# A change to a kernel

A Trainium2 kernel in raw Bass. Each change is traced through the code before it is run; then its result is given, and at the end why.

## The inputs

From the reference program:

~~~python
D_MODEL = 1024
BATCH = 1
SEQ = 512
DEPTH = 1
DEC_BATCH = 8
DEC_SEQ = 16
PAST_LEN = 512
CHUNK = 64
D_CONV = 1024
CONV_W = 3
N_RET_HEADS = 4
RET_DK = 256
RET_DV = 512
D_RET_QK = N_RET_HEADS * RET_DK
D_RET_V = N_RET_HEADS * RET_DV
D_FF = 2816
ROPE_BASE = 10000.0
LN_EPS = 1e-5
GN_EPS = 1e-6
ALPHA = (2 * DEPTH) ** 0.25
BETA = (8 * DEPTH) ** -0.25
SPLITS = (D_CONV, D_CONV, D_CONV, D_RET_QK, D_RET_QK, D_RET_V, D_RET_V, D_MODEL, D_MODEL)
D_IN = sum(SPLITS)
kernel_name = "hybrid_shortconv_retention_macaron_deepnorm_step"
_drawn_inputs = setup_inputs
def setup_inputs(seed: int = 0) -> dict:
    key = jax.random.key(seed)
    ks = jax.random.split(key, 24)
    f32 = jnp.float32
    def nrm(k, shape, scale):
        return jax.random.normal(k, shape, f32) * scale
    def gain(k):
        return 1.0 + nrm(k, (DEPTH, D_MODEL), 0.02)
    def bias(k):
        return nrm(k, (DEPTH, D_MODEL), 0.02)
    col_scale = jnp.concatenate([
        jnp.full((n,), BETA if i in (2, 5) else 1.0, f32) for i, n in enumerate(SPLITS)])
    return {
        "x_prompt": nrm(ks[0], (BATCH, SEQ, D_MODEL), 1.0),
        "x_sample": nrm(ks[1], (DEC_BATCH, DEC_SEQ, D_MODEL), 1.0),
        "cache_conv": nrm(ks[2], (DEPTH, DEC_BATCH, CONV_W - 1, D_CONV), 1.0),
        "state_ret": nrm(ks[3], (DEPTH, DEC_BATCH, N_RET_HEADS, RET_DK, RET_DV), 1.0),
        "ln1_g": gain(ks[4]),
        "ln1_b": bias(ks[5]),
        "ffn1_w_up": nrm(ks[6], (DEPTH, D_MODEL, 2 * D_FF), D_MODEL ** -0.5),
        "ffn1_w_down": nrm(ks[7], (DEPTH, D_FF, D_MODEL), BETA * D_FF ** -0.5),
        "w_in": nrm(ks[8], (DEPTH, D_MODEL, D_IN), D_MODEL ** -0.5) * col_scale,
        "conv_w": nrm(ks[9], (DEPTH, CONV_W, D_CONV), CONV_W ** -0.5),
        "w_conv_br": nrm(ks[10], (DEPTH, D_CONV, D_MODEL), BETA * D_CONV ** -0.5),
        "w_ret_br": nrm(ks[11], (DEPTH, D_RET_V, D_MODEL), BETA * D_RET_V ** -0.5),
        "w_out": nrm(ks[12], (DEPTH, D_MODEL, D_MODEL), BETA * D_MODEL ** -0.5),
        "ln2_g": gain(ks[13]),
        "ln2_b": bias(ks[14]),
        "ffn2_w_up": nrm(ks[15], (DEPTH, D_MODEL, 2 * D_FF), D_MODEL ** -0.5),
        "ffn2_w_down": nrm(ks[16], (DEPTH, D_FF, D_MODEL), BETA * D_FF ** -0.5),
        "ln3_g": gain(ks[17]),
        "ln3_b": bias(ks[18]),
    }
def setup_inputs(seed=0):
    import zlib
    import numpy as np
    out = dict(_drawn_inputs(seed))
    spreads = {}
    factors = {'ln2_g': 2.717, 'ln2_b': 2.836, 'ln3_g': 2.875, 'ln3_b': 2.903}
    for name, (base, spread) in spreads.items():
        noise = np.random.default_rng([zlib.crc32(name.encode()), seed]).standard_normal(out[name].shape)
        drawn = base * np.exp(spread * noise) if base else spread * noise
        out[name] = __import__('jax').numpy.asarray(drawn.astype(out[name].dtype))
    for name, factor in factors.items():
        out[name] = (out[name] * factor).astype(out[name].dtype)
    return out
~~~

## The kernel

This version passes the check below. Parts that the changes do not touch are left out, as marked.

~~~python
from contextlib import ExitStack
import concourse.bass as bass
import numpy as np
from concourse import mybir
D = 1024
NP, NS_, TS = 512, 8, 16
NT = NP + NS_ * TS
TT = NT // 128
PT = NP // 128
HALF = NT // 2
KT = D // 128
D_FF = 2816
# ... lines 13 to 15 left out
H, DK, DV = 4, 256, 512
# ... lines 17 to 26 left out
LEAD = 1
X_PIECES = [(half, range(k, k + 2)) for half in range(2) for k in range(0, KT, 2)]
NSPL = 3
FIRST_PARTS = [(0, (u,)) for u in range(4)] + [(j, us) for j in range(1, KT // 2) for us in ((0, 1, 2), (3,))]
FIRST_LOADS = [(0, 0, 2), (0, 2, 4)] + [(j, 0, 4) for j in range(1, KT // 2)]
# ... lines 32 to 38 left out
HEAD_BANKS = 62
# ... lines 40 to 77 left out
PROJECTIONS = [(what, j) for j, more in enumerate((("s0", "s1", "gc1"), ("s2", "s3", "gr1"), ("s4", "gc2", "gr2"),
# ... lines 79 to 84 left out
PROJ_BANKS = 2 * 4 + 3 * QUADS + 2 * TT * len(GROUPS) + 2 * TT + 2 * 4
HEADS_BANKS = PROJ_BANKS + 3 * len(PROJECTIONS) + 1 + 2 * 2 + 2 * KT
# ... lines 87 to 111 left out
    def __init__(self, at=0):
        self.at = at
# ... lines 114 to 117 left out
    def add(self, k=1):
        self.at += k
# ... lines 120 to 181 left out
def build_layer(nc, a):
# ... lines 183 to 185 left out
    with ctx:
# ... lines 187 to 206 left out
        ones = sb("ones", [128, HALF], f32r)
# ... lines 208 to 229 left out
        pu = Region(slab).take("pu", [128, 2, 3, HALF])
# ... lines 231 to 233 left out
        th, tl = fm.take("th", [128, 4, 4 * HALF], f32r), fm.take("tl", [128, 4, 4 * HALF], f32r)
        t32 = nc.alloc_sbuf_tensor_at("t32", [128, 4, 4 * HALF], f32, offset=fm.at - 4 * 16 * HALF)
# ... lines 236 to 241 left out
        x_first = Region(h_at).take("x_first", [128, 2, KT, HALF])
        ct = [nc.alloc_sbuf_tensor_at(f"ct{n}", [128, 4, NT], f32, offset=at + 4 * HALF)
              for n, at in enumerate((xh_at, xl_at))]
        def quad_tile(n):
            return ct[n][:, :, 0:HALF]
        pm = Region(h_at)
        ccbuf, cy = pm.take("ccbuf", [128, 4, HALF]), pm.take("cy", [128, 4, HALF])
        ctp = [pm.take(f"ctp{n}", [128, 4, HALF]) for n in range(2)]
# ... lines 250 to 259 left out
        ogh, ogl = om.take("ogh", [128, 4, NT], f32r), om.take("ogl", [128, 4, NT], f32r)
# ... lines 261 to 270 left out
        SC0 = [0, 512, 896, 1152, 1280]
# ... lines 272 to 275 left out
        on = Region(hm.at).take("on", [128, PT, DV])
# ... lines 277 to 279 left out
        sch, scl = hm.take("sch", [128, 1408], f32r), hm.take("scl", [128, 1408], f32r)
# ... lines 281 to 284 left out
        v4 = [sv.take(n, [128, DV], f32r) for n in ("v4h", "v4l")]
# ... lines 286 to 291 left out
        xt = Region(sums_at + 4 * 16 * HALF)
        xt.level_with(xh_at)
        t_at = [xt.at + 16 * HALF * n for n in range(4)]
# ... lines 295 to 309 left out
        def first_part(plain, beside, n):
            j, us = FIRST_PARTS[n]
            c = slice(256 * j, 256 * j + 256)
# ... lines 313 to 318 left out
        def load_of_part(n):
            j, us = FIRST_PARTS[n]
            return next(m for m, (i, u0, u1) in enumerate(FIRST_LOADS) if i == j and u0 <= us[0] < u1)
        ps = ctx.enter_context(nc.psum_tensor("ps", [128, 8, 512], f32))
# ... lines 323 to 336 left out
        psum_full, psum_free = sem("psum_full"), sem("psum_free")
# ... lines 338 to 357 left out
        head_ready = sem("head_ready")
        packed = sem("packed")
        keys_masked = sem("keys_masked")
        swish_sig_made, swish_made, swish_in, k4_made = (
            sem(n) for n in ("swish_sig_made", "swish_made", "swish_in", "k4_made"))
# ... lines 363 to 391 left out
        def pair(b):
            return ps[:, b:b + 2, 0:HALF]
# ... lines 394 to 397 left out
        def gated_parts(n):
            if n < 4:
                dp, pt = n // 2, n % 2
                dvs = slice(2 * dp, 2 * dp + 2)
# ... lines 402 to 404 left out
                return part(ogh), part(ogl), tmp, part(sg)
            return ogh[:, :, NP:NT], ogl[:, :, NP:NT], four(ogt[:, 0:512]), sg[:, :, NP:NT]
        U_V, U_K, U_SC, U_O0, U_OP, U_G = 0, 5, 10, 14, 15, 19
# ... lines 408 to 410 left out
        assert U_S0 + 8 == HEAD_BANKS
        def slot_free(engine, c):
# ... lines 413 to 416 left out
            elif c in FIRST_IN_DEAD:
                engine.wait_ge(psum_full, HEADS_BANKS + H * HEAD_BANKS)
            elif used_before(c):
                engine.wait_ge(chunk_used, used_before(c))
        def load_first(engine, n):
            j, u0, u1 = FIRST_LOADS[n]
            engine.dma_start(opening[:, j, u0:u1, :], a["opening"][j, :, u0:u1, :]).then_inc(first_loaded[n], 16)
        @block.sync
        def _(sync):
# ... lines 426 to 443 left out
            def load_x(n):
                half, ks = X_PIECES[n]
                f = slice(ks[0], ks[-1] + 1)
# ... lines 447 to 472 left out
                if not is_spilled(q):
                    return
                what, j = PROJECTIONS[q]
                if is_gate(q):
                    sync.wait_ge(gate_made, gates_made(q))
                    at = 2 * int(what[2])
                    dst = a["gate_c" if what[1] == "c" else "gate_r"][:, at:at + 2, :]
                elif is_swish(q):
                    sync.wait_ge(swish_made, swishes(q + 1))
                    (h0, m0), (h1, m1) = swish_tiles(int(what[1]))
                    dst = (a["swish"][h0, :, m0:m1 + 1, :] if h0 == h1 else
                           a["swish"][h0:h1 + 1, :, m0, :].rearrange("h p c -> p h c"))
                else:
                    sync.wait_ge(psum_free, PROJ_BANKS + 3 * (q + 1))
                    dst = a["qk"][j, "qk".index(what)]
                sync.dma_start(dst, tiles_of(ctp[q % 2])).then_inc(spilled[q % 2], 16)
            def projections():
                load(4)
                fourth = SECOND + FIRST_UNITS - 1
                sync.wait_ge(raw_loaded[slot_of(fourth)], 16 * loads_of_slot(fourth))
                sync.wait_ge(hi_loaded[slot_of(fourth)], 16 * high_loads_of_slot(fourth))
                for t0, t1 in ((0, EARLY), (EARLY, TT)):
                    sync.wait_ge(z_ready, t1)
                    sync.dma_start(a["z_scratch"][:, t0:t1, :], z[:, t0:t1, :]).then_inc(z_saved, 16)
                load(2)
                load_quad(1)
                load(1)
                sync.wait_ge(gate_made, 4)
                sync.dma_start(a["gate_c"][:, 0:2, :], yr[:, 0:2, :]).then_inc(gates_saved, 16)
                sync.dma_start(a["gate_r"][:, 0:2, :], yr[:, 2:4, :]).then_inc(gates_saved, 16)
                for q in range(1, len(PROJECTIONS)):
                    load_quad(1)
                    spill(q - 1)
                load(2)
                sync.wait_ge(conv_ready, KT)
                sync.wait_ge(gates_saved, 32)
                for p in range(2):
                    sync.wait_ge(spilled[p], 16 * spills(len(PROJECTIONS), p))
                for m in range(0, KT, 2):
                    sync.dma_start(yr[:, m:m + 2, :], a["gate_c"][:, m:m + 2, :]).then_inc(gate_c_in[m // 2], 16)
                sync.wait_ge(gate_made, GATES)
                sync.dma_start(a["gate_r"][:, 6:8, :], tiles_of(ccbuf)).then_inc(last_gates_saved, 16)
                load(KT - 3)
            def head_loads(i):
                load(HEAD_CHUNKS - 2)
                sync.wait_ge(psum_full, HEADS_BANKS + i * HEAD_BANKS + U_O0 + 1)
# ... lines 519 to 525 stand in the diff
            projections()
            for i in range(H - 1):
                head_loads(i)
                load(2)
            head_loads(H - 1)
            sync.wait_ge(last_gates_saved, 16)
            sync.wait_ge(mix_saved, 16 * 4)
            sync.wait_ge(psum_full, HEADS_BANKS + (H - 1) * HEAD_BANKS + U_T)
            for n in range(KT // 2):
                ms = slice(2 * n, 2 * n + 2)
                sync.dma_start(gate_r[:, ms, :], a["gate_r"][:, ms, :]).then_inc(gate_r_in[n], 16)
                sync.dma_start(mix[:, ms, :], a["mix"][:, ms, :]).then_inc(mix_in[n], 16)
                if n in (0, 2):
                    load(1)
            load(KT)
            sync.wait_ge(merged_ready, KT)
            for slot in range(4):
                sync.wait_ge(state_out[slot], 32 * H)
            load_quad(2)
            load_quad(2)
            ffn(1)
            for t in range(ADDED, TT - 1):
                sync.wait_ge(y_done, t - ADDED + 1)
                sync.dma_start(y_rows(t), y[:, t, :]).then_inc(y_out, 16)
            sync.wait_ge(y_done, TT - ADDED + 1)
            sync.dma_start(cols(1, 512, y_rows(TT - 1)), cols(1, 512, y[:, TT - 1, :])).then_inc(y_out, 16)
            assert (ck.at, qk.at) == (CHUNKS, sum(QUAD_COUNT))
        @block.gpsimd
        def _(pool):
            ck, hk, qk = Count(FIRST_HI), Count(FIRST_HI), Count()
            def high(n):
                while hk.at < min(n, CHUNKS):
                    c = hk.at
                    r = slot_of(c)
                    if c not in BY_ACT:
                        slot_free(pool, c)
                        pool.dma_start(w_hi(r), a["weights"][c]).then_inc(hi_loaded[r], 16)
                    hk.add()
            def low():
                c = ck.at
                high(c + 1)
                r = slot_of(c)
                pool.wait_ge(raw_loaded[r], 16 * loads_of_slot(c))
                if c in BY_ACT:
                    pool.wait_ge(hi_made, BY_ACT.index(c) + 1)
                else:
# ... lines 572 to 656 left out
        def _(pe):
# ... lines 658 to 665 left out
            def mm3(out, lhs, rhs, start, stop, adds=False):
                mm(out, lhs[1], rhs[0], start, False, adds)
                mm(out, lhs[0], rhs[1], False, False, adds)
                return mm(out, lhs[0], rhs[0], False, stop, adds)
            def bank(n=1):
                b = bk.at % 8
                if bk.past(8):
                    pe.wait_ge(psum_free, bk(n - 8))
                bk.add(n)
                return b
# ... lines 676 to 681 left out
            def idle_products(n, b):
                for _ in range(n):
                    mm(ps[:, b, 0:HALF], ones[:, 0:128], ones[:, :], True, True)
            def unit(w_of, x_hi, x_lo, kts, x_wait=None):
                b = bank(2)
                for half in range(2):
                    c = slice(half * HALF, (half + 1) * HALF)
                    for k in range(kts):
                        if x_wait:
                            x_wait(half, k)
                        last = mm3(ps[:, (b + half) % 8, 0:HALF], w_of(k), (x_hi[:, k, c], x_lo[:, k, c]),
                                   k == 0, k == kts - 1)
                    last.then_inc(psum_full, 1)
            def by_halves(own, w_ofs, x, kts, before_half, chunk_each=False, before_unit=None,
                          before_k=None):
                for half in range(2):
                    before_half(half)
                    c = slice(half * HALF, (half + 1) * HALF)
                    for u, w_of in enumerate(w_ofs):
                        if before_unit:
                            before_unit(half, u)
                        for k in range(kts):
                            if before_k:
                                before_k(half, u, k)
                            last = mm3(ps[:, (own + 2 * u) % 8 + half, 0:HALF], w_of(k),
                                       (x[0][:, k, c], x[1][:, k, c]), k == 0, k == kts - 1)
                        if half == 1:
                            last.then_inc(psum_full, 2)
                            owed[0] = chunk_each
# ... lines 711 to 714 left out
            def natural(n_chunks, l_hi, l_lo, before=None, led=None):
                b0 = bk.at - LEAD if led is not None else bk.at
                def product(s, k, t):
                    if k == 0:
                        bank()
                    tok, kk = slice(t * 128, (t + 1) * 128), k % 2
                    last = mm3(ps[:, (b0 + t) % 8, :], (l_hi[:, k, tok], l_lo[:, k, tok]),
                               (cols(kk, 512, w_hi(s)), cols(kk, 512, w_lo(s))),
                               k == 0, k == 2 * n_chunks - 1)
                    if k == 2 * n_chunks - 1:
                        last.then_inc(psum_full, 1)
# ... lines 726 to 734 left out
            def out_products():
                b0 = bk.at
                done = {}
                def product(s, half, k, t):
                    at = last_bank(t, half)
                    n = done[t, half] = done.get((t, half), 0) + 1
                    if n == 1:
                        pe.wait_ge(psum_free, b0 + at - 7)
                    tok, kk = slice(t * 128, (t + 1) * 128), k % 2
                    last = mm3(ps[:, (b0 + at) % 8, :], (xh[:, k, tok], xl[:, k, tok]),
                               (cols(kk, 512, w_hi(s)), cols(kk, 512, w_lo(s))), n == 1, n == KT)
                    if n == KT:
                        last.then_inc(psum_full, 1)
# ... lines 748 to 769 left out
            def last_products(b0, bank_of, freed):
                done = {(t, 0): 2 for t in range(LEAD)}
                def product(s, half, k, t):
                    n = done[t, half] = done.get((t, half), 0) + 1
                    if n == 1:
                        pe.wait_ge(psum_free, b0 + freed(t, half))
                    tok, kk = slice(t * 128, (t + 1) * 128), k % 2
                    last = mm3(ps[:, (b0 + bank_of(t, half)) % 8, :], (hh[:, k, tok], hl[:, k, tok]),
                               (cols(kk, 512, w_hi(s)), cols(kk, 512, w_lo(s))), n == 1, n == 4)
                    if n == 4:
                        last.then_inc(psum_full, 1)
# ... lines 781 to 823 left out
            def first_down():
                slots, b0 = [], bk.at
                def product(n, t, k):
                    tok = slice(t * 128, (t + 1) * 128)
                    last = mm3(ps[:, (b0 + n * TT + t) % 8, :], (hh[:, k, tok], hl[:, k, tok]),
                               (cols(k, 512, w_hi(slots[n])), cols(k, 512, w_lo(slots[n]))), k == 0, k == 1)
                    if k == 1:
                        last.then_inc(psum_full, 1)
                wide = [(0, t) for t in range(TT)] + [(1, t) for t in range(8 - TT)]
                for k in range(2):
                    pe.wait_ge(h_ready, hr(k + 1))
                    for n, t in wide:
                        if k == 0:
                            if t == 0:
                                slots.append(chunk())
                            bank()
# ... lines 840 to 842 left out
                for t in range(8 - TT, TT):
                    bank()
# ... lines 845 to 847 left out
            def lead_down():
                pe.wait_ge(h_ready, hr(2))
                s = chunk()
                for t in range(LEAD):
                    b, tok = bank(), slice(t * 128, (t + 1) * 128)
                    for kk in range(2):
                        mm3(ps[:, b, :], (hh[:, kk, tok], hl[:, kk, tok]),
                            (cols(kk, 512, w_hi(s)), cols(kk, 512, w_lo(s))), kk == 0, False)
                return s
            def product(bank_at, slot, x, start):
                for k in range(4):
                    last = mm3(ps[:, bank_at, 0:HALF], (cols(k, 128, wqh[:, slot, :]), cols(k, 128, wql[:, slot, :])),
                               (x[0][:, k, :], x[1][:, k, :]), start and k == 0, k == 3, adds=not start)
                return last
            first_half, second_half = slice(0, HALF), slice(HALF, NT)
# ... lines 863 to 867 left out
            def first_product(n):
                pe.wait_ge(quad_ready, operand(n, A11))
                roles[n] = bank_roles(bank(3))
                bk.add(banks_of(n) - 3)
                product(roles[n][0], SLOT[A11], b11, True).then_inc(chain_full, 1)
            def quad(n):
# ... lines 874 to 905 left out
                product(w, SLOT[S4], b22, False).then_inc(psum_full, banks_of(n))
                return led
            def opening_units():
                own = bk.at
                bk.add(2 * FIRST_UNITS)
                def products(u, half, k, passes):
                    w, x, c = (w_hi(slot_of(u)), w_lo(slot_of(u))), (xh, xl), slice(half * HALF, (half + 1) * HALF)
                    for w_part, x_part in passes:
                        last = mm(ps[:, (own + 2 * u + half) % 8, 0:HALF], cols(k, 128, w[w_part]),
                                  x[x_part][:, k, c], k == 0 and (w_part, x_part) == passes[0] and start[0],
                                  k == KT - 1 and (w_part, x_part) == (0, 0))
                    return last
# ... lines 918 to 921 left out
                for k in range(2):
                    products(0, 0, k, ((0, 0),))
                start[0] = False
                pe.wait_ge(first_low, 1)
                for k in range(2):
                    products(0, 0, k, ((1, 0),))
                start[0] = True
                pe.wait_ge(first_hi, 1)
                for k in range(2):
                    products(1, 0, k, ((0, 0),))
                start[0] = False
                pe.wait_ge(x_ready, 1)
                for k in range(2):
                    products(0, 0, k, ((0, 1),))
                pe.wait_ge(first_low, 2)
                for k in range(2):
                    products(1, 0, k, ((1, 0), (0, 1)))
                start[0] = True
                for n, (j, us) in enumerate(FIRST_PARTS):
# ... lines 941 to 944 left out
                    for u in us:
                        for k in range(2 * j, 2 * j + 2):
                            products(u, 0, k, all_three)
                for u in range(FIRST_UNITS):
                    ck.add()
                    for k in range(KT):
                        if u == 0 and k % 2 == 0:
                            pe.wait_ge(x_ready, KT // 2 + k // 2 + 1)
                        last = products(u, 1, k, all_three)
                    last.then_inc(psum_full, 2)
# ... lines 955 to 979 left out
            def to_T(pieces):
                for t, q in pieces:
                    b = bank()
# ... lines 983 to 988 left out
                    for k in range(4):
                        last = nc.tensor.transpose(cols(k, 128, ps[:, transposed_bank(b, t, q), :]),
                                                   cols(4 * q + k, 128, z[:, t, :]), ident[:, :])
                        if owed[0]:
                            owed[0] = False
                            last.then_inc(chunk_used, 1)
                    last.then_inc(psum_full, 1)
# ... lines 996 to 999 left out
            def first_units():
                own, kept = bk.at, (zr.at - EARLY) * 2
                used = []
                def products(u, half, k, which, start, stop):
                    s, c = used[u], slice(half * HALF, (half + 1) * HALF)
                    w_part, x_part = which
                    w_of, x_of = (w_hi(s), w_lo(s))[w_part], (xh, xl)[x_part]
                    return mm(ps[:, (own + 2 * u + half) % 8, 0:HALF], cols(k, 128, w_of), x_of[:, k, c], start, stop)
# ... lines 1008 to 1020 left out
                for q in range(2):
                    ks = range(4 * q, 4 * q + 4)
                    pe.wait_ge(x_high, kept + HIGHS_BEFORE[q])
                    for k in ks:
                        products(0, 0, k, (0, 0), k == 0, False)
# ... lines 1026 to 1028 left out
                    for k in ks:
                        products(0, 0, k, (0, 1), False, False)
                assert chunk() == s0
                for k in range(KT):
                    products(0, 0, k, (1, 0), False, k == KT - 1)
                for u in range(1, FIRST_UNITS - 1):
# ... lines 1035 to 1039 left out
                    for k in range(KT):
                        products(u, 0, k, (1, 0), k == 0, False)
                        products(u, 0, k, (0, 1), False, False)
                        products(u, 0, k, (0, 0), False, k == KT - 1)
# ... lines 1044 to 1046 left out
                pe.wait_ge(x_kept, kept + 3)
                for k in range(KT):
                    products(u, 0, k, (0, 0), k == 0, False)
                    products(u, 0, k, (0, 1), False, False)
                late_tiles()
                assert chunk() == s
                for k in range(KT):
                    products(u, 0, k, (1, 0), False, k == KT - 1)
                for u in range(FIRST_UNITS):
                    pe.wait_ge(x_kept, kept + 2 * EARLY + u + 1)
                    for k in range(KT):
                        if u == 0 and k % 4 == 0:
                            pe.wait_ge(x_low, kept + 2 * EARLY + (TT - EARLY) * (k // 4 + 1))
                        products(u, 1, k, (1, 0), k == 0, False)
                        products(u, 1, k, (0, 1), False, False)
                        last = products(u, 1, k, (0, 0), False, k == KT - 1)
                    last.then_inc(psum_full, 2)
                    owed[0] = True
            def transposed(srcs, done=True):
                b = bank()
                for k, src in enumerate(srcs):
                    last = nc.tensor.transpose(cols(k, 128, ps[:, b, :]), src, ident[:, :])
                    if owed[0]:
                        owed[0] = False
                        last.then_inc(chunk_used, 1)
                last.then_inc(psum_full, 1)
            def head_wait():
                hd.add()
                pe.wait_ge(head_ready, hd())
            def state_products(group, slots):
                for bb in slots:
                    kc.add()
                    pe.wait_ge(keys_masked, kc())
                    for d in range(2):
                        b = bank()
                        last = mm(ps[:, b, :], km[:, bb, d * 128:(d + 1) * 128],
                                  vp[:, bb, :], True, True)
                    last.then_inc(psum_full, 2)
            def cross(group, i):
                b = bank()
                for bb in range(4):
                    pe.wait_ge(state_in[bb], i * 48 + 16 * (group + 1))
                for d in range(2):
                    for bb in range(4):
                        rows = slice(32 * bb, 32 * bb + 32)
                        last = mm(ps[rows, b, :], qx[:, 2 * group + d, rows], cols(d, DV, state[:, bb, :]),
# ... lines 1093 to 1098 stand in the diff
                head_wait()
                for t in range(TT):
                    transposed([rot[:, k, t * 128:(t + 1) * 128] for k in range(2)])
                for j in range(TT):
                    if j != 4:
                        b = bank()
                    at, q0, n = (0, j * 128, NP - j * 128) if j < 3 else ((j - 3) * 256, (j - 1) * 128, 256)
                    kt = slice(j * 128, (j + 1) * 128)
                    for d in range(2):
                        last = mm3(ps[:, b, at:at + n], (kh[:, d, kt], kl[:, d, kt]),
                                   (qh[:, d, q0:q0 + n], ql[:, d, q0:q0 + n]), d == 0, d == 1)
                    if j != 3:
                        last.then_inc(psum_full, 1)
# ... lines 1112 to 1120 stand in the diff
                        last = mm3(ps[:, b, :], (sch[:, c:c + 128], scl[:, c:c + 128]),
                                   (vh[:, j, :], vl[:, j, :]), j == 0, j == t)
                    last.then_inc(psum_full, 1)
                assert bk.at - u0 == U_G
                unit_of_chunk()
                bk.add()
                assert bk.at - u0 == U_O1
                assert cross(1, i) == samples
                pe.wait_ge(psum_free, u0 + U_G)
                for dp in range(2):
                    for t in range(0, PT, 2):
                        transposed([cols(2 * dp + k, 128, on[:, t + n, :]) for n in range(2) for k in range(2)])
                assert bk.at - u0 == U_SP
                for d in range(2):
                    b = bank()
                    c = slice(d * 128, (d + 1) * 128)
                    for j in range(PT):
                        last = mm3(ps[:, b, :], (knh[:, j, c], knl[:, j, c]), (vh[:, j, :], vl[:, j, :]),
                                   j == 0, j == PT - 1)
                    last.then_inc(psum_full, 1)
                    if d == 0:
                        assert bk.at - u0 == U_T5
                        pe.wait_ge(psum_free, u0 + U_T + 1)
                        transposed([cols(k, 128, on5[:, :]) for k in range(4)])
                assert bk.at - u0 == U_S1A
                state_products(1, (0, 1))
                assert bk.at - u0 == U_OUT
                for m in range(4):
                    s = chunk()
# ... lines 1150 to 1157 stand in the diff
                    owed[0] = True
                    if m == 0:
                        state_products(1, (2, 3))
                state_products(0, range(4))
            def projections():
                first_units()
                assert bk.at == PROJ_BANKS
                for q in range(len(PROJECTIONS)):
                    quad(PROJ + q)
                unit_of_chunk()
                unit_of_chunk(zh, zl, lambda half, k: pe.wait_ge(conv_ready, k + 1))
                for _ in range(KT - 1):
                    unit_of_chunk(zh, zl)
            ffn(True)
            pe.wait_ge(consts_in, 32)
            begin_stage()
            projections()
            assert bk.at == HEADS_BANKS
            for i in range(H):
                head(i)
            out_products()
            begin_stage()
            ffn(False)
            assert ck.at == CHUNKS
        @block.scalar
        def _(act):
            bk, root, ad, sn, hi, kept = (Count() for _ in range(6))
            roles, merged = {}, {}
            def result(ins):
                ad.add()
                ins.then_inc(act_done, 1)
            def copy(out, in_, **kw):
                return nc.scalar.activation(out, in_, ACT.Copy, **kw)
            def full(n=1):
                b = bk.at % 8
                bk.add(n)
                act.wait_ge(psum_full, bk())
                return b
            def ln_load(k):
                act.dma_start(lng[:, :], a[f"ln{k}_g"].to_broadcast([128, D])).then_inc(ln_in, 16)
                act.dma_start(lnb[:, :], a[f"ln{k}_b"].to_broadcast([128, D])).then_inc(ln_in, 16)
            def quad_hi_part(n, what):
                act.wait_ge(quad_loaded[2 * (n % NQRAW) + (what != A11)], 16 * (n // NQRAW + 1))
                if what == S12:
                    act.wait_ge(later_sums, 2 * n + 1)
                if what == S3:
# ... lines 1204 to 1209 left out
            def chain_copy(n, product, out, **kw):
                act.wait_ge(chain_full, chained(n, product))
                copy(out, ps[:, roles[n][0], 0:HALF], **kw).then_inc(chain_copied, 1)
# ... lines 1213 to 1332 left out
            def high_part(t, q, b):
                part = slice(4 * q, 4 * q + 4), slice(t * 128, (t + 1) * 128)
                copy(xh[:, part[0], part[1]], four(ps[:, b, :])).then_inc(x_high, 1)
            def natural_part(t, q, b):
                part = slice(4 * q, 4 * q + 4), slice(t * 128, (t + 1) * 128)
# ... lines 1338 to 1340 left out
            def to_T(pieces):
# ... lines 1342 to 1344 left out
                for n, piece in enumerate(HIGH_ORDER if early else pieces):
                    act.wait_ge(psum_full, at + pieces.index(piece) + 1)
# ... lines 1347 to 1359 left out
            for n, (half, ks) in enumerate(X_PIECES):
                c, f = slice(half * HALF, (half + 1) * HALF), slice(ks[0], ks[-1] + 1)
# ... lines 1362 to 1436 left out
            def head(i):
                u0 = bk.at
# ... lines 1439 to 1446 left out
                for t in range(TT):
                    b = full()
                    result(copy(vh[:, t, :] if t < PT else v4[0][:, :], ps[:, b, :]))
# ... lines 1450 to 1455 left out
                act.wait_ge(psum_free, u0 + U_K)
                pack(vp, 0, v4[0])
                pack(vp, 1, v4[1])
                pack(vp, 2, v4[0])
# ... lines 1460 to 1464 left out
                bk.add(U_G - U_SC)
                def gate(half):
                    b = full()
                    result(nc.scalar.activation(cols(half, HALF, sg[:, SWISH_TILES, :]), ps[:, b, 0:HALF], ACT.Sigmoid))
# ... lines 1469 to 1486 left out
                state_store(i, 1, (0, 1), u0 + U_S1A)
                act.wait_ge(psum_free, u0 + U_S1A)
# ... lines 1489 to 1492 left out
                act.wait_ge(psum_full, u0 + U_S1B + 4)
                masked_keys(0)
                state_store(i, 1, (2, 3), u0 + U_S1B)
# ... lines 1496 to 1500 left out
                state_store(i, 0, range(4), u0 + U_S0)
                bk.add(u0 + HEAD_BANKS - bk.at)
# ... lines 1503 to 1516 left out
            act.wait_ge(psum_full, bk(EARLY))
# ... lines 1518 to 1563 left out
        def _(dve):
            bk, ad, st, hr, zr, root, lo, xc = (Count() for _ in range(8))
            V = nc.vector
            def step(ins):
                st.add()
                ins.then_inc(dve_step, 1)
            def after():
                dve.wait_ge(dve_step, st())
            def full(n=1):
                b = bk.at % 8
                bk.add(n)
                dve.wait_ge(psum_full, bk())
# ... lines 1576 to 1581 left out
            def split(hi, lo, x):
                step(V.tensor_copy(hi, x))
                after()
# ... lines 1585 to 1601 left out
            def x_sum(stage, n):
                def quarter(k, half):
                    return (xin[:, k:k + 4, half * HALF:(half + 1) * HALF] if stage else x_first[:, half, k:k + 4, :])
# ... lines 1605 to 1659 left out
            def conv_prompt(j, m):
                u, y, c = tile(ccbuf, m), tile(cy, m), 2 * j + m
                after()
                dve.wait_ge(conv_made, j)
                step(V.tensor_scalar(y[:, 0:NP], u[:, 0:NP], conv_weight(2, c), None, ALU.mult))
                for n in (1, 0):
                    late = 2 - n
                    after()
                    step(V.scalar_tensor_tensor(out=y[:, late:NP], in0=u[:, 0:NP - late], scalar=conv_weight(n, c),
                                                in1=y[:, late:NP], op0=ALU.mult, op1=ALU.add))
            def conv_sample(j):
# ... lines 1671 to 1673 left out
                after()
                for u, y, old, c in parts:
                    step(V.tensor_scalar(y, u, conv_weight(2, c), None, ALU.mult))
                for n in (1, 0):
                    late = 2 - n
                    after()
# ... lines 1680 to 1683 left out
                for n in (1, 0):
                    after()
# ... lines 1686 to 1692 left out
            def after_projection(q):
# ... lines 1694 to 1705 left out
                if what == "cb":
                    after()
# ... lines 1708 to 1710 left out
            def quad(n):
# ... lines 1712 to 1727 left out
                if projects:
                    after()
                    if q and spills(q, q % 2):
                        dve.wait_ge(spilled[q % 2], 16 * spills(q, q % 2))
                elif m % 2:
                    after()
                elif m:
                    dve.wait_ge(h_summed, m // 2)
                tt(c[:, 3, :], pu[:, n % 2, 2, :], ps[:, w, 0:HALF], ALU.subtract).then_inc(c22_made, 1)
# ... lines 1737 to 1745 left out
                tt(c[:, 0:2, :], pu[:, n % 2, 0:2, :], ps[:, y:y + 2, 0:HALF], ALU.add).then_inc(psum_free, banks_of(n))
# ... lines 1747 to 1759 left out
            def rotate(raw_tile):
                after()
# ... lines 1762 to 1765 left out
                after()
                step(tt(rot[:, 0, :], rope[:, 0, :], rot[:, 0, :], ALU.subtract))
                step(tt(rot[:, 1, :], rope[:, 1, :], rot[:, 1, :], ALU.add))
                after()
# ... lines 1770 to 1870 left out
            def inv_of_root(c0, c1):
# ... lines 1872 to 1874 left out
                after()
                step(tt(t, inv, inv, ALU.mult))
                after()
                step(tt(t, t, rt[:, 0, c0:c1], ALU.mult))
                after()
                step(V.tensor_scalar(t, t, -0.5, 1.5, ALU.mult, ALU.add))
                after()
                step(tt(inv, inv, t, ALU.mult))
                after()
# ... lines 1884 to 1886 left out
            def inv_deviation(tiles):
                after()
                for t in tiles:
                    step(V.bn_aggr(mv[:, t, :], stats[:, t, :]))
                after()
                inv_root(tiles[0], tiles[-1] + 1, LN_EPS / ALPHA ** 2)
            def scale_and_shift(tiles, parts=((slice(0, D), z_ready),)):
                for t in tiles:
                    for c, ready in parts:
                        step(V.scalar_tensor_tensor(out=z[:, t, c], in0=z[:, t, c], scalar=mv[:, t, 0:1],
                                                    in1=lng[:, c], op0=ALU.subtract, op1=ALU.mult))
                        after()
                        V.scalar_tensor_tensor(out=z[:, t, c], in0=z[:, t, c], scalar=rt[:, 2, t:t + 1],
                                               in1=lnb[:, c], op0=ALU.mult, op1=ALU.add).then_inc(ready, 1)
            def end_stage(k, scale, residual=z):
# ... lines 1902 to 1920 left out
                scale_and_shift(early[2:], ((slice(0, D // 2), half_ready), (slice(D // 2, D), z_ready)))
# ... lines 1922 to 1939 left out
            def last_norm(scale):
                b0 = bk.at
                def summed(half, t):
                    full()
                    zt = cols(half, 512, z[:, t, :])
                    V.scalar_tensor_tensor(out=zt, in0=ps[:, (b0 + final_bank(t, half)) % 8, :], scalar=scale, in1=zt,
# ... lines 1946 to 1955 left out
                def inv_deviation_of(tiles):
                    c = slice(tiles[0], tiles[-1] + 1)
# ... lines 1958 to 1962 left out
                    after()
                    if len(tiles) == 1:
                        step(V.scalar_tensor_tensor(out=t, in0=inv, scalar=inv, in1=v, op0=ALU.mult, op1=ALU.mult))
                    else:
                        step(tt(t, inv, inv, ALU.mult))
                        after()
                        step(tt(t, t, v, ALU.mult))
                    after()
                    step(V.scalar_tensor_tensor(out=inv, in0=t, scalar=3.0, in1=inv, op0=ALU.subtract, op1=ALU.mult))
                    after()
# ... lines 1973 to 1988 left out
                for t in range(ADDED, TT - 1):
                    scale_and_bias(t, (slice(0, D),))
# ... lines 1991 to 1994 left out
                scale_and_bias(TT - 1, (slice(0, 512), slice(512, D)))
# ... lines 1996 to 1999 left out
            def to_T(pieces):
                early = pieces is EARLY_PIECES
                at = bk.at
                for t, q in LOW_ORDER if early else pieces:
# ... lines 2004 to 2006 left out
                    dve.wait_ge(psum_full, at + n + 1)
                    dve.wait_ge(x_high, highs(xc(), (t, q)))
                    part = slice(4 * q, 4 * q + 4), slice(t * 128, (t + 1) * 128)
# ... lines 2010 to 2025 left out
            for n, (half, ks) in enumerate(X_PIECES):
                c, f = slice(half * HALF, (half + 1) * HALF), slice(ks[0], ks[-1] + 1)
# ... lines 2028 to 2032 left out
            ffn(0)
            end_stage(1, 0.5 / ALPHA)
            projections()
            step(V.memset(vp[96:128, :, :].bitcast(f32), 0.0))
            step(V.memset(kp[96:128, :, :].bitcast(f32), 0.0))
            def normalise(b, c, out, freed=1):
                V.tensor_scalar(out, ps[:, b, :], mv[:, c, 0:1], rt[:, 2, c:c + 1],
                                ALU.subtract, ALU.mult).then_inc(psum_free, freed)
            def signal_head():
                after()
                V.memset(rt[:, 3, 5:6], 0.0).then_inc(head_ready, 1)
            def gated(n):
                b = full()
                _, _, tmp, silu = gated_parts(n)
                if n < 4:
                    tt(tmp, ps[:, b, :].rearrange("p (t k r) -> p t k r", t=2, k=2), silu,
                       ALU.mult).then_inc(psum_free, 1)
                else:
                    tt(tmp, four(ps[:, b, :]), silu, ALU.mult).then_inc(psum_free, 1)
            def gated_lo(n):
                act_result()
                hi, lo, tmp, _ = gated_parts(n)
                step(tt(lo, tmp, hi.bitcast(f32), ALU.subtract))
            def head(i):
                u0 = bk.at
                if i:
                    query(i)
                rotate(k_raw)
                split(kh[:, :, :], kl[:, :, :], rot[:, :, :]).then_inc(head_ready, 1)
                for t in range(TT):
                    b = full()
                    act_result()
                    hi, lo = (vh[:, t, :], vl[:, t, :]) if t < PT else (v4[0][:, :], v4[1][:, :])
                    tt(lo, ps[:, b, :], hi.bitcast(f32), ALU.subtract).then_inc(psum_free, 1)
                bk.add(U_SC - U_K)
                def decayed(j, c0, n, at, more=0):
                    return tt(sc[:, SC0[j]:SC0[j] + n], ps[:, (u0 + U_SC + min(j, 3)) % 8, c0:c0 + n],
                              ht[:, at:at + n], ALU.mult)
                def scores_split(c0, c1):
                    step(V.tensor_copy(sch[:, c0:c1], sc[:, c0:c1]))
                    after()
                    return tt(scl[:, c0:c1], sc[:, c0:c1], sch[:, c0:c1].bitcast(f32), ALU.subtract)
                full()
                step(decayed(0, 0, NP, HT_S))
                full()
                step(decayed(1, 0, NP - 128, HT_S))
# ... lines 2079 to 2085 stand in the diff
                step(decayed(3, 128, 128, HT_S))
                bk.add()
                decayed(4, 384, 128, HT_M).then_inc(psum_free, 5)
                dve.wait_ge(psum_free, bk())
                after()
                scores_split(SC0[2], SC0[4] + 128).then_inc(head_ready, 1)
                for t in (PT, *range(PT)):
                    hi, lo = (knh[:, t, :], knl[:, t, :]) if t < PT else (k4[0][:, :], k4[1][:, :])
                    last = split(hi, lo, kd[:, t, :])
                    if t == PT:
                        last.then_inc(k4_made, 1)
                    else:
                        step(last)
                banks = []
                for c in range(PT):
                    banks.append(full())
                    step(V.bn_stats(stats[:, c, 0:6], ps[:, banks[c], :]))
                after()
                V.memset(rt[:, 3, 0:1], 0.0)
                for c in range(PT):
                    step(V.bn_aggr(mv[:, c, :], stats[:, c, 0:6]))
                after()
                inv_root(0, PT, GN_EPS)
                for c in range(PT):
                    normalise(banks[c], c, on[:, c, :])
                for half in range(2):
                    act_result()
                    s, b = cols(half, HALF, sg[:, SWISH_TILES, :]), full()
                    tt(s, ps[:, b, 0:HALF], s, ALU.mult).then_inc(psum_free, 1)
                dve.wait_ge(swish_in, 16 * (i + 1))
                bk.add(2)
                b5 = (bk.at - 1) % 8
                dve.wait_ge(psum_full, bk())
                step(V.bn_stats(stats[:, 5, 0:6], ps[:, b5, :]))
                after()
                V.memset(rt[:, 3, 5:6], 0.0)
                step(V.bn_aggr(mv[:, 5, :], stats[:, 5, 0:6]))
                after()
                ask_root(5, 6, GN_EPS)
                gated(0)
                inv_of_root(5, 6)
                normalise(b5, 5, on5[:, :], 2)
                gated(1)
                dve.wait_ge(psum_free, bk(-1))
                gated_lo(0)
                after()
# ... lines 2132 to 2138 stand in the diff
                    dve.wait_ge(sp_out, i * 16)
                def kept_product(d):
                    b = full()
                    V.tensor_copy(sp[:, d, :], ps[:, b, :]).then_inc(psum_free, 1)
                kept_product(0)
                after()
                gated(4)
                gated_lo(3)
                signal_head()
                kept_product(1)
                gated_lo(4)
                signal_head()
                def new_state(slots, loads):
                    for slot in slots:
                        dve.wait_ge(state_in[slot], i * 48 + 16 * loads)
                        for d in range(2):
                            b = full()
                            s = cols(d, DV, state[:, slot, :])
                            V.scalar_tensor_tensor(out=s, in0=s, scalar=ht[:, HT_G:HT_G + 1], in1=ps[:, b, :],
                                                   op0=ALU.mult, op1=ALU.add).then_inc(psum_free, 1)
                new_state((0, 1), 2)
                def branch(m):
                    b = full(2)
                    if i:
                        ins = tt(two(yr[:, m, :]), pair(b), two(yr[:, m, :]), ALU.add)
                    else:
                        ins = V.tensor_copy(two(yr[:, m, :]), pair(b))
                    ins.then_inc(psum_free, 2)
                    added[m] = bk()
                def merge(m):
                    if m % 2 == 0:
                        dve.wait_ge(gate_r_in[m // 2], 16)
                        dve.wait_ge(mix_in[m // 2], 16)
                    dve.wait_ge(psum_free, added[m])
                    step(tt(yr[:, m, :], yr[:, m, :], gate_r[:, m, :], ALU.mult))
                    after()
                    tt(yr[:, m, :], yr[:, m, :], mix[:, m, :], ALU.add).then_inc(merged_sum, 1)
                def merge_lo(m):
                    dve.wait_ge(merged_hi, m + 1)
                    tt(xl[:, m, :], yr[:, m, :], xh[:, m, :].bitcast(f32), ALU.subtract).then_inc(merged_ready, 1)
                added = {}
                if i == 0:
                    dve.wait_ge(mix_saved, 16 * 4)
                branch(0)
                branch(1)
                new_state((2, 3), 2)
# ... lines 2185 to 2231 left out
    half = DK // 2
# ... lines 2233 to 2238 left out
def quad_chunks(ffn1_up, w_in, ffn2_up):
# ... lines 2240 to 2249 left out
    for w, pairs in ((ffn1_up, ffn_columns), (w_in, columns), (ffn2_up, ffn_columns)):
        for cs in pairs:
            for rows in (slice(0, D // 2), slice(D // 2, D)):
# ... lines 2253 to 2292 left out
    for half in range(2):
# ... lines 2294 to 2296 left out
def kernel(x_prompt, x_sample, cache_conv, state_ret, ln1_g, ln1_b, ffn1_w_up, ffn1_w_down, w_in, conv_w,
# ... lines 2298 to 2305 left out
    ins = {
        "x_T": x.T.reshape(KT, 128, 2, HALF).transpose(1, 2, 0, 3),
# ... lines 2308 to 2342 left out
~~~

## The check

Each version is built for the chip and then run in the instruction-level simulator with its race detector on. The run must end, and the outputs must be finite and agree with the reference within bounds. A version can fail by a data race, a semaphore race, a deadlock, NaN or inf, wrong values, a read of memory that it has not written, or a refusal by the build. The simulator fills memory that was never written with NaN and refuses most reads of bytes that still belong to an earlier tile.

## Change 1, to the kernel above

~~~diff
--- before.py
+++ after.py
@@ -519,7 +519,7 @@
                 for slot in range(4):
                     sync.dma_start(state[:, slot, :].rearrange("p (k e) -> p k e", k=2),
                                    dram_state("state_ret", 1, slot, i)).then_inc(state_in[slot], 16)
-                sync.wait_ge(psum_full, HEADS_BANKS + i * HEAD_BANKS + U_OP + 1)
+                sync.wait_ge(psum_full, HEADS_BANKS + i * HEAD_BANKS + U_OP + 2)
                 sync.wait_ge(packed, i * 24 + 12)
                 sync.dma_start(sg[:, 0:SWISH_TILES, :], a["swish"][i]).then_inc(swish_in, 16)
             ffn(0)
@@ -1093,6 +1093,25 @@
                                   (group, d) == (0, 0), True, adds=(group, d) != (0, 0))
                 last.then_inc(psum_full, 1 + group)
                 return b
+            def first_branch_units(w_ofs):
+                b0 = bk.at
+                bk.add(4)
+                def products(u, half, ks):
+                    c = slice(half * HALF, (half + 1) * HALF)
+                    for k in ks:
+                        last = mm3(ps[:, (b0 + 2 * u + half) % 8, 0:HALF], w_ofs[u](k),
+                                   (ogh[:, k, c], ogl[:, k, c]), k == 0, k == 3)
+                    return last
+                for ks in ((0, 1), (2, 3)):
+                    head_wait()
+                    for u in range(2):
+                        if ks[0] == 0:
+                            pe.wait_ge(psum_free, b0 + 2 * u + 1 - 8)
+                        products(u, 0, ks)
+                head_wait()
+                pe.wait_ge(psum_free, b0 + 4 - 8)
+                for u in range(2):
+                    products(u, 1, range(4)).then_inc(psum_full, 2)
             def head(i):
                 u0 = bk.at
                 natural(4, xh, xl)
@@ -1112,9 +1131,11 @@
                 assert bk.at - u0 == U_O0
                 samples = cross(0, i)
                 head_wait()
-                c = slice(SC0[4], SC0[4] + 128)
-                mm3(ps[:, samples, :], (sch[:, c], scl[:, c]), (v4[0][:, :], v4[1][:, :]), False, True, True)
                 for t in range(PT):
+                    if t == 1:
+                        head_wait()
+                        c = slice(SC0[4], SC0[4] + 128)
+                        mm3(ps[:, samples, :], (sch[:, c], scl[:, c]), (v4[0][:, :], v4[1][:, :]), False, True, True)
                     b = bank()
                     for j in range(t + 1):
                         c = SC0[j] + (t - j) * 128
@@ -1150,8 +1171,7 @@
                     w_ofs = [lambda k, u=u: (cols(2 * k + u, 128, w_hi(s)), cols(2 * k + u, 128, w_lo(s)))
                              for u in range(2)]
                     if m == 0:
-                        bank(4)
-                        by_halves(bk.at - 4, w_ofs, (ogh, ogl), 4, lambda half: head_wait())
+                        first_branch_units(w_ofs)
                     else:
                         for w_of in w_ofs:
                             unit(w_of, ogh, ogl, 4)
@@ -2079,7 +2099,8 @@
                 act_result(TT)
                 V.memset(mv[:, TT, 0:1], 0.0).then_inc(psum_free, TT)
                 after()
-                step(scores_split(0, SC0[2]))
+                dve.wait_ge(psum_free, u0 + U_SC)
+                scores_split(0, SC0[2]).then_inc(head_ready, 1)
                 full()
                 step(decayed(2, 0, 256, HT_S))
                 full()
@@ -2132,7 +2153,7 @@
                 gated(2)
                 dve.wait_ge(psum_free, bk(-1))
                 gated_lo(1)
-                after()
+                signal_head()
                 gated(3)
                 gated_lo(2)
                 if i:
~~~

### Trace

1. The hunks in order.
 - Sync `head_loads`: the `psum_full` threshold before the `sg` swish load goes from `U_OP + 1` to `U_OP + 2`.
 - PE: new `first_branch_units`, touching four PSUM banks, `ogh`/`ogl`, three `head_wait()` calls and three distinct `psum_free` thresholds, with `psum_full` raised by 2 twice.
 - PE scores-times-values: the `samples` product (`sch`/`scl` from 1280, `v4`) moves from before t=0 to t=1, behind a second `head_wait()`.
 - PE m=0: `bank(4)` and `by_halves` are replaced.
 - DVE: the first `scores_split` loses `step`, gains a `psum_free` wait and raises `head_ready`.
 - DVE: `after()` following `gated_lo(1)` becomes `signal_head()`.

2. Bank numbers in a head, relative to u0. V takes 0–4, K transposes 5–9, scores 10–13 (j=3 and j=4 share 13), samples 14, outputs 15–18, gate 19–20, one skipped 21, and `cross(1)` 22. Since 22 and 14 agree mod 8, `assert cross(1, i) == samples` holds. Gated transposes take 23–26, `U_SP` is 27, on5 is 28, the second kept product 29, `state_products(1,(0,1))` 30–33, and m=0 34–37. Then come 38–41, 42–53 and 54–61, giving 62, which is `HEAD_BANKS`.

3. Does the `head_ready` count balance? Increments per head were 4: the kh/kl split, the second `scores_split`, and `signal_head` after `gated_lo(3)` and `gated_lo(4)`. There are now 6. PE waits were 4: one at the key transposes, one at the outputs, two in `by_halves`. They are now 1 + 2 + 3 = 6. Order of increments: (1) kh/kl, (2) scores 0:896, (3) scores 896:1408, (4) after `gated_lo(1)`, (5) after `gated_lo(3)`, (6) after `gated_lo(4)`. All printed increments come from the DVE, so no other producer can meet a threshold. Balanced.

4. Does each output product find its scores? At t=0 only `c = SC0[0]`, columns 0:128, is read, inside 0:896 of signal 2. At t=1 the second `head_wait()` comes first, so columns 1280:1408 for samples are covered by signal 3. For t=2, `SC0[2]` = 896 is also signal 3. `scl` is written by the very instruction carrying the increment, and `sch` was stepped and waited for by `after()` inside `scores_split`. `vl` and `v4` were produced before the K banks were freed, with `act_result` for their high parts. Every read is covered.

5. Does the early start of t=0 collide in PSUM? `bank()` for index 15 waits for `psum_free` u0+8. That needs the K release, the memset that adds TT, bringing the count to u0+10. Index 15 shares the bank of 7; 16 and 17 share those of 8 and 9. Scores 10–13, which the DVE still reads, lie in four other banks. Index 18 reuses 10 and needs u0+11, which only `decayed(4, ...).then_inc(psum_free, 5)` supplies. The PSUM page of the Trainium skill makes same bank and quadrant the collision condition, and none meets it here.

6. Does moving the samples product break accumulation? `cross(0)` starts bank 14. The t=0 product uses bank 15, and its `first_mm` clears only bits of its own bank, per the same page. The later `mm3(..., False, True, True)` therefore adds to bank 14 as before. Bank 14's reader waits for `psum_full` u0+23, long after.

7. Who could overwrite `v4` too early, now that bank 15's completion no longer proves the samples product done? The sync load of `sg` waits on `U_OP + 2`: u0+17, met by t=1's last product, issued after the samples product. The Trainium skill states that MATMULs complete in program order, so u0+17 proves the `v4` reads finished. The ACT gate write into `sg` waits for u0+20. DVE writes to `on` follow `full()` four times, u0+19. The sync `state` loads wait on U_O0+1, which preceded the samples product before the change too; `state` is not its operand. Any unseen ACT or Pool waiter on this threshold lies in omitted lines. The printed overwriters are ordered.

8. The DVE wait `dve.wait_ge(psum_free, u0 + U_SC)` asks for u0+10. V frees 5, the memset frees 5, and both are issued earlier on the DVE. It is reachable.

9. Does dropping `step` lose an order? The first tt reads `sc[0:896]` and writes `scl`. `decayed(2..4)` write from 896 on, disjoint. The second split writes `sch`/`scl` 896:1408, disjoint. The next head's `decayed(0, ...)` rewrites `sc` only after `full()` on score banks, which PE produces after waiting on this head's `head_ready`. PE orders it.

10. The added `signal_head()` still begins with `after()`, then memsets `rt[:, 3, 5:6]`. `inv_of_root(5, 6)` ended with its steps waited for, and `normalise` reads rt row 2. Later signals rewrite the same dummy word on the same engine, with a completed step between. Nothing there reads a changed value.

11. Does `first_branch_units` read `ogh`/`ogl` before they exist? `gated_parts`: n=0 and 1 give rows 0:2 for prompt tokens 0:256 and 256:512; n=2 and 3 give rows 2:4; n=4 gives tokens 512:640. Half 0 is tokens 0:320. With `ks` (0,1) it needs n=0,1: signal 4. With (2,3) it needs n=2,3: signal 5. Half 1, 320:640, also needs n=4: signal 6. High parts by ACT are covered because `gated_lo` calls `act_result()` before stepping the low part. The split matches.

12. Are its banks free? The DVE raises `psum_free` thus: gate to 21, `gated(0)` 22, `normalise(b5, ..., 2)` 24, `gated(1)` 25, `gated(2)` 26, `gated(3)` 27, `kept_product(0)` 28, `gated(4)` 29, `kept_product(1)` 30. Unit 0 half 0 is index 34, the bank of 26, wait 34+1−8 = 27: `gated(3)` done. Unit 1 half 0 is 36, the bank of 28, wait 29: `gated(4)` done. Half 1 is 35 and 37, banks of 27 and 29, wait 30: `kept_product(1)` done. Exact in each case.

13. Can those waits deadlock? While PE sits at m=0, the DVE needs transposes 23–26, kept products 27 and 29, and on5's 28, all issued by PE before `U_OUT`. `gated(4)`, needed for 29, precedes signal 5 on the DVE; `kept_product(1)` precedes signal 6. For i>0 `sp_out` concerns the previous head. `new_state((0, 1), 2)` comes after the signals. No cycle.

14. Groups and counts: in half 0, each bank gets k=0,1, then the other bank, then k=2,3 with start false. The banks differ, so neither start clears the other's bits. `psum_full` goes 34→36→38; `branch(0)` waits for 36, set by unit 0's half 1, issued after its half 0. `bk.add(4)` keeps the assertions. `by_halves` left `owed[0]` False; the printed `owed[0] = True` still follows. `s` is bound before the lambdas are used.

15. Weighing: counts, banks, operand ranges and the moved `v4` read all close. The riskiest access is the half-0 read of `ogh`/`ogl` rows 0:2 before the other gated parts exist, closed by `signal_head()` after `gated_lo(1)`; next is the `v4` read, closed by `U_OP + 2`. The remaining doubt lies in omitted lines that might rely on `U_OP + 1` or on `head_ready`. The forecast is a pass.

Verdict before the run: it passes the check (chance of passing: 90 in 100).

### Result

The version passed the check. It also gave the right result on a Trainium2 chip.

## Why change 1 passed

A near version failed with a data race:

~~~text
RaceCondition: Single-core race (core 0)
WRITE(sg_108) without proper synchronization with prior op READ(v4h_106) which is PE instruction #6044, but this WRITE is only synchronized with PE instructions through #6035. The current op is SDMA packets on HWDGE queue of SP (qSPDynamicHW) engines 0,1,2,3,4,5,6,7,8,9,10,11,12,13,14,15 (#188 on engine 0).
Prior Instruction I-8565 :  PE Matmult out=[dt.float32@ps_set+1024:[[4096, 128], [1, 512]]] in=[dt.float32r@v4h_106_set:[[512, 128], [1, 512]], dt.float32r@sch_101_set+1280:[[1408, 128], [1, 128]]] start_tensor_calc=False stop_tensor_calc=True tile_size=(128, 128) tile_position=(0, 0) 
[cut]
~~~

From that version to this one:

~~~diff
--- before.py
+++ after.py
@@ -520,5 +520,5 @@
                     sync.dma_start(state[:, slot, :].rearrange("p (k e) -> p k e", k=2),
                                    dram_state("state_ret", 1, slot, i)).then_inc(state_in[slot], 16)
-                sync.wait_ge(psum_full, HEADS_BANKS + i * HEAD_BANKS + U_OP + 1)
+                sync.wait_ge(psum_full, HEADS_BANKS + i * HEAD_BANKS + U_OP + 2)
                 sync.wait_ge(packed, i * 24 + 12)
                 sync.dma_start(sg[:, 0:SWISH_TILES, :], a["swish"][i]).then_inc(swish_in, 16)
@@ -1133,5 +1133,5 @@
                 head_wait()
                 for t in range(PT):
-                    if t == 2:
+                    if t == 1:
                         head_wait()
                         c = slice(SC0[4], SC0[4] + 128)
~~~

The place most likely to break is the `samples` product, the last printed reader of `v4` on PE. It now runs behind t=0's outputs, while sync later loads `sg` over the same bytes. Two lines keep it right: `if t == 1:` issues the product before t=1's output products, and the sync wait is `U_OP + 2`, u0+17, which t=1's last product raises. MATMULs complete in program order, as the Trainium skill's TensorE page states, so u0+17 implies the `v4` reads have ended.

The near version had `if t == 2:` with `U_OP + 1`. That threshold, u0+16, is t=0's last product. After it come t=1's two `mm3` calls, six matmuls, then the three of the samples product. The message fits: the write is synchronized through #6035, and #6044 is nine later, the third matmul of the samples `mm3`, reading `v4h` with `sch` at column 1280. The overwriting access is the HWDGE load of `sg`.

Before the change the product preceded t=0, so `U_OP + 1` covered it. Either edit alone would leave the product issued after the awaited increment (not run). The deciding rule, that a wait covers only instructions up to its increment, follows from the code and the message.

The trace in hindsight. Step 7 decided it: it asked who overwrites `v4` and closed that with u0+17 and in-order matmul completion. The `head_ready` count of six against six, and the m=0 thresholds 27, 29 and 30, recount correctly. Step 10's claim that `inv_of_root` ended with its steps waited for, step 11's token ranges and step 14's use of `owed` rest partly on left-out lines. Step 7's doubt about unseen ACT or Pool waiters, and step 15's about `head_ready`, are settled by the pass so far as the check and the chip run show.

To carry over. When a product is moved later on the TensorE queue, find every wait on another engine that stood for the end of its operand reads, and check that its threshold is now raised by the moved product's own last matmul or by a matmul issued after it.
